# FFN up-projection weight sums: three of the four per-pair additions moved from the vector engine to GpSimd, interleaved with the squaring of hidden blocks

A Trainium2 kernel in raw Bass, reviewed for correctness before it was run.

## The reference

~~~python
import jax, jax.numpy as jnp
from jax import lax
import numpy as np
D_MODEL = 2048
BATCH = 1
SEQ = 256
DEPTH = 2
CHUNK = 64
N_MIXERS = 2
N_A = (DEPTH + N_MIXERS - 1) // N_MIXERS
N_B = DEPTH // N_MIXERS
NORM_EPS = 1e-6
SGU_BLOCK = 128
SGU_WIDTH = 2 * D_MODEL
SGU_GROUPS = 16
SGU_GROUP_DIM = SGU_WIDTH // SGU_GROUPS
MLA_HEADS = 16
Q_LORA_RANK = 448
KV_LORA_RANK = 512
QK_NOPE_DIM = 128
QK_ROPE_DIM = 64
V_HEAD_DIM = 128
MLA_WIDTH = MLA_HEADS * V_HEAD_DIM
ROPE_THETA = 10000.0
Q_BLOCK = 128
def rms_norm(x, g):
    xf = x.astype(jnp.float32)
    y = xf * lax.rsqrt(jnp.mean(xf * xf, axis=-1, keepdims=True) + NORM_EPS)
    return (y * g.astype(jnp.float32)).astype(x.dtype)
def layer_norm(x, g):
    xf = x.astype(jnp.float32)
    mu = jnp.mean(xf, axis=-1, keepdims=True)
    var = jnp.mean(jnp.square(xf - mu), axis=-1, keepdims=True)
    return ((xf - mu) * lax.rsqrt(var + NORM_EPS) * g.astype(jnp.float32)).astype(x.dtype)
def apply_rope(x, cos, sin):
    xf = x.astype(jnp.float32)
    x1, x2 = jnp.split(xf, 2, axis=-1)
    return jnp.concatenate([x1 * cos - x2 * sin, x1 * sin + x2 * cos], axis=-1).astype(x.dtype)
def sgu_mixer(h, w_in, norm_g, w_s, b_s, w_out):
    B, S, _ = h.shape
    u, v, z = jnp.split(h @ w_in, 3, axis=-1)
    u = jax.nn.gelu(u, approximate=False)
    v = layer_norm(jax.nn.gelu(v, approximate=False), norm_g)
    t_chunk = jnp.arange(SGU_BLOCK) // CHUNK
    mask = (t_chunk[None, :] <= t_chunk[:, None]).astype(w_s.dtype)
    w = w_s * mask[None]
    vb = v.reshape(B, S // SGU_BLOCK, SGU_BLOCK, SGU_GROUPS, SGU_GROUP_DIM)
    vm = jnp.einsum('gts,bnsgc->bntgc', w, vb) + b_s.T[:, :, None]
    y = u * vm.reshape(B, S, SGU_WIDTH) * jax.nn.silu(z)
    return y @ w_out
def chunk_causal_attention(q_nope, q_rope, k_nope, k_rope, v):
    B, S, H, _ = q_nope.shape
    nqb = S // Q_BLOCK
    scale = (QK_NOPE_DIM + QK_ROPE_DIM) ** -0.5
    k_chunk = jnp.arange(S) // CHUNK
    def to_blocks(t):
        return jnp.moveaxis(t.reshape(B, nqb, Q_BLOCK, *t.shape[2:]), 1, 0)
    def one_block(args):
        idx, qn, qr = args
        s = (jnp.einsum('bqhd,bkhd->bhqk', qn, k_nope)
             + jnp.einsum('bqhd,bkd->bhqk', qr, k_rope)).astype(jnp.float32) * scale
        q_chunk = (idx * Q_BLOCK + jnp.arange(Q_BLOCK)) // CHUNK
        mask = k_chunk[None, :] <= q_chunk[:, None]
        p = jax.nn.softmax(jnp.where(mask, s, -1e30), axis=-1).astype(v.dtype)
        return jnp.einsum('bhqk,bkhd->bqhd', p, v)
    out = lax.map(one_block, (jnp.arange(nqb), to_blocks(q_nope), to_blocks(q_rope)))
    return jnp.moveaxis(out, 0, 1).reshape(B, S, H, V_HEAD_DIM)
def mla_mixer(h, w_in, q_norm_g, kv_norm_g, w_uq, w_ukv, w_out):
    B, S, _ = h.shape
    o1 = Q_LORA_RANK
    o2 = o1 + KV_LORA_RANK
    o3 = o2 + QK_ROPE_DIM
    cq, ckv, k_rope, z = jnp.split(h @ w_in, [o1, o2, o3], axis=-1)
    q = (rms_norm(cq, q_norm_g) @ w_uq).reshape(B, S, MLA_HEADS, QK_NOPE_DIM + QK_ROPE_DIM)
    kv = (rms_norm(ckv, kv_norm_g) @ w_ukv).reshape(B, S, MLA_HEADS, QK_NOPE_DIM + V_HEAD_DIM)
    q_nope, q_rope = q[..., :QK_NOPE_DIM], q[..., QK_NOPE_DIM:]
    k_nope, v = kv[..., :QK_NOPE_DIM], kv[..., QK_NOPE_DIM:]
    pos = jnp.arange(S, dtype=jnp.float32)
    inv_freq = ROPE_THETA ** (-jnp.arange(0, QK_ROPE_DIM, 2, dtype=jnp.float32) / QK_ROPE_DIM)
    ang = pos[:, None] * inv_freq[None, :]
    cos, sin = jnp.cos(ang), jnp.sin(ang)
    q_rope = apply_rope(q_rope, cos[:, None, :], sin[:, None, :])
    k_rope = apply_rope(k_rope, cos, sin)
    o = chunk_causal_attention(q_nope, q_rope, k_nope, k_rope, v)
    y = o.reshape(B, S, MLA_WIDTH) * jax.nn.silu(z)
    return y @ w_out
def first_inputs(seed: int = 0) -> dict:
    key = jax.random.key(seed)
    ks = jax.random.split(key, 17)
    f32 = jnp.float32
    D = D_MODEL
    def nrm(k, shape, s):
        return jax.random.normal(k, shape, f32) * s
    def gain(k, shape):
        return 1.0 + 0.05 * jax.random.normal(k, shape, f32)
    mla_in_cols = Q_LORA_RANK + KV_LORA_RANK + QK_ROPE_DIM + MLA_WIDTH
    return {
        'x': nrm(ks[0], (BATCH, SEQ, D), 1.0),
        'c': nrm(ks[1], (BATCH, D), 1.0),
        'ada_w': nrm(ks[2], (DEPTH, D, 3 * D), 0.5 * D ** -0.5),
        'ada_b': nrm(ks[3], (DEPTH, 3 * D), 0.01),
        'pre_g': gain(ks[4], (DEPTH, D)),
        'post_g': gain(ks[5], (DEPTH, D)),
        'sgu_w_in': nrm(ks[6], (N_A, D, 3 * SGU_WIDTH), D ** -0.5),
        'sgu_norm_g': gain(ks[7], (N_A, SGU_WIDTH)),
        'sgu_w_s': nrm(ks[8], (N_A, SGU_GROUPS, SGU_BLOCK, SGU_BLOCK), SGU_BLOCK ** -0.5),
        'sgu_b_s': gain(ks[9], (N_A, SGU_GROUPS, SGU_BLOCK)),
        'sgu_w_out': nrm(ks[10], (N_A, SGU_WIDTH, D), SGU_WIDTH ** -0.5),
        'mla_w_in': nrm(ks[11], (N_B, D, mla_in_cols), D ** -0.5),
        'mla_q_norm_g': gain(ks[12], (N_B, Q_LORA_RANK)),
        'mla_kv_norm_g': gain(ks[13], (N_B, KV_LORA_RANK)),
        'mla_w_uq': nrm(ks[14], (N_B, Q_LORA_RANK, MLA_HEADS * (QK_NOPE_DIM + QK_ROPE_DIM)), Q_LORA_RANK ** -0.5),
        'mla_w_ukv': nrm(ks[15], (N_B, KV_LORA_RANK, MLA_HEADS * (QK_NOPE_DIM + V_HEAD_DIM)), KV_LORA_RANK ** -0.5),
        'mla_w_out': nrm(ks[16], (N_B, MLA_WIDTH, D), MLA_WIDTH ** -0.5),
    }
def first_block(x, c, ada_w, ada_b, pre_g, post_g, sgu_w_in, sgu_norm_g, sgu_w_s, sgu_b_s, sgu_w_out,
              mla_w_in, mla_q_norm_g, mla_kv_norm_g, mla_w_uq, mla_w_ukv, mla_w_out):
    cond = jax.nn.silu(c)
    for i in range(DEPTH):
        mod = cond @ ada_w[i] + ada_b[i]
        shift, scale, gate = jnp.split(mod, 3, axis=-1)
        h = rms_norm(x, pre_g[i]) * (1 + scale[:, None, :]) + shift[:, None, :]
        j = i // N_MIXERS
        if i % N_MIXERS == 0:
            y = sgu_mixer(h, sgu_w_in[j], sgu_norm_g[j], sgu_w_s[j], sgu_b_s[j], sgu_w_out[j])
        else:
            y = mla_mixer(h, mla_w_in[j], mla_q_norm_g[j], mla_kv_norm_g[j], mla_w_uq[j], mla_w_ukv[j], mla_w_out[j])
        x = x + gate[:, None, :] * rms_norm(y, post_g[i])
    return x
DEPTH_2 = 1
HG_HEADS = 8
HG_KDIM = 128
HG_VDIM = 128
HG_QF = HG_HEADS * HG_KDIM
HG_WIDTH = HG_HEADS * HG_VDIM
HG_CHUNK = 64
AT_HEADS = 16
AT_KV_HEADS = 2
AT_HEAD_DIM = 64
AT_GROUP = AT_HEADS // AT_KV_HEADS
AT_WIDTH = AT_HEADS * AT_HEAD_DIM
AT_KV_WIDTH = AT_KV_HEADS * AT_HEAD_DIM
WINDOW = 128
BLOCK = 128
D_FF = 4 * D_MODEL
EPS = 1e-6
SPLIT_SIZES = (HG_QF, HG_QF, HG_WIDTH, HG_WIDTH, AT_WIDTH, AT_KV_WIDTH, AT_KV_WIDTH, D_MODEL, D_MODEL)
D_IN = sum(SPLIT_SIZES)
def rmsnorm(x, g):
    xf = x.astype(jnp.float32)
    y = xf * lax.rsqrt(jnp.mean(xf * xf, axis=-1, keepdims=True) + EPS)
    return (y * g.astype(jnp.float32)).astype(x.dtype)
def alibi_slopes(n):
    return jnp.asarray(2.0 ** (-8.0 * (np.arange(n, dtype=np.float32) + 1.0) / n), dtype=jnp.float32)
def hgrn2(q, f_logit, i, lb):
    bsz, t_len, _ = q.shape
    n_chunks = t_len // HG_CHUNK
    c = HG_CHUNK
    lb = lb.astype(jnp.float32)
    qf = jax.nn.silu(q.astype(jnp.float32))
    fg = lb + (1.0 - lb) * jax.nn.sigmoid(f_logit.astype(jnp.float32))
    kf = 1.0 - fg
    logf = jnp.log(fg)
    def chunks(a, d):
        return a.reshape(bsz, n_chunks, c, HG_HEADS, d).transpose(0, 1, 3, 2, 4)
    q_c = chunks(qf, HG_KDIM)
    k_c = chunks(kf, HG_KDIM)
    g_c = chunks(logf, HG_KDIM)
    v_c = chunks(i.astype(jnp.float32), HG_VDIM)
    cum = jnp.cumsum(g_c, axis=3)
    ref = cum[:, :, :, c // 2 - 1:c // 2]
    a = jnp.einsum('bnhck,bnhsk->bnhcs', q_c * jnp.exp(cum - ref), k_c * jnp.exp(ref - cum))
    causal = jnp.tril(jnp.ones((c, c), dtype=bool))
    a = jnp.where(causal, a, 0.0)
    o_intra = jnp.einsum('bnhcs,bnhsv->bnhcv', a, v_c)
    last = cum[:, :, :, -1:]
    q_out = q_c * jnp.exp(cum)
    k_state = k_c * jnp.exp(last - cum)
    decay_last = jnp.exp(last[:, :, :, 0, :])
    def step(state, xs):
        qo, ks, vs, dl = xs
        o = jnp.einsum('bhck,bhkv->bhcv', qo, state)
        state = dl[..., None] * state + jnp.einsum('bhck,bhcv->bhkv', ks, vs)
        return state, o
    xs = (jnp.moveaxis(q_out, 1, 0), jnp.moveaxis(k_state, 1, 0),
          jnp.moveaxis(v_c, 1, 0), jnp.moveaxis(decay_last, 1, 0))
    s0 = jnp.zeros((bsz, HG_HEADS, HG_KDIM, HG_VDIM), jnp.float32)
    _, o_inter = lax.scan(step, s0, xs)
    o = o_intra + jnp.moveaxis(o_inter, 0, 1)
    return o.transpose(0, 1, 3, 2, 4).reshape(bsz, t_len, HG_HEADS, HG_VDIM)
def swa_sinks(q, k, v, sinks):
    bsz, t_len = q.shape[0], q.shape[1]
    nb = t_len // BLOCK
    qb = q.reshape(bsz, nb, BLOCK, AT_KV_HEADS, AT_GROUP, AT_HEAD_DIM)
    pad = jnp.zeros((bsz, BLOCK, AT_KV_HEADS, AT_HEAD_DIM), k.dtype)
    def band(a):
        ap = jnp.concatenate([pad, a], axis=1).reshape(bsz, nb + 1, BLOCK, AT_KV_HEADS, AT_HEAD_DIM)
        return jnp.concatenate([ap[:, :-1], ap[:, 1:]], axis=2)
    kb = band(k)
    vb = band(v)
    scale = AT_HEAD_DIM ** -0.5
    s = jnp.einsum('bnqhgd,bnkhd->bnhgqk', qb, kb).astype(jnp.float32) * scale
    qi = jnp.arange(BLOCK)[:, None]
    kj = jnp.arange(2 * BLOCK)[None, :]
    dist = qi + BLOCK - kj
    in_band = (dist >= 0) & (dist < WINDOW)
    blk = jnp.arange(nb)[:, None, None]
    valid = in_band[None] & ((blk > 0) | (kj[None] >= BLOCK))
    slopes = alibi_slopes(AT_HEADS)
    bias = -slopes[:, None, None] * dist.astype(jnp.float32)[None]
    s = s + bias.reshape(AT_KV_HEADS, AT_GROUP, BLOCK, 2 * BLOCK)[None, None]
    s = jnp.where(valid[None, :, None, None], s, -jnp.inf)
    sink = sinks.astype(jnp.float32).reshape(AT_KV_HEADS, AT_GROUP)[None, None, :, :, None, None]
    m = jnp.maximum(jnp.max(s, axis=-1, keepdims=True), sink)
    p = jnp.exp(s - m)
    p = p / (jnp.sum(p, axis=-1, keepdims=True) + jnp.exp(sink - m))
    o = jnp.einsum('bnhgqk,bnkhd->bnqhgd', p.astype(v.dtype), vb)
    return o.reshape(bsz, t_len, AT_WIDTH)
def second_inputs(seed: int = 0) -> dict:
    key = jax.random.key(seed)
    ks = jax.random.split(key, 14)
    f32 = jnp.float32
    L = DEPTH_2
    return {
        "x": jax.random.normal(ks[0], (BATCH, SEQ, D_MODEL), f32),
        "norm_mix": 1.0 + 0.1 * jax.random.normal(ks[1], (L, D_MODEL), f32),
        "w_in": jax.random.normal(ks[2], (L, D_MODEL, D_IN), f32) * D_MODEL ** -0.5,
        "lb_logits": 0.5 * jax.random.normal(ks[3], (L, HG_QF), f32),
        "hg_norm": 1.0 + 0.1 * jax.random.normal(ks[4], (L, HG_VDIM), f32),
        "q_norm": 1.0 + 0.1 * jax.random.normal(ks[5], (L, AT_HEAD_DIM), f32),
        "k_norm": 1.0 + 0.1 * jax.random.normal(ks[6], (L, AT_HEAD_DIM), f32),
        "sinks": 0.5 * jax.random.normal(ks[7], (L, AT_HEADS), f32),
        "w_hg_out": jax.random.normal(ks[8], (L, HG_WIDTH, D_MODEL), f32) * HG_WIDTH ** -0.5,
        "w_at_out": jax.random.normal(ks[9], (L, AT_WIDTH, D_MODEL), f32) * AT_WIDTH ** -0.5,
        "w_out": jax.random.normal(ks[10], (L, D_MODEL, D_MODEL), f32) * D_MODEL ** -0.5,
        "norm_ffn": 1.0 + 0.1 * jax.random.normal(ks[11], (L, D_MODEL), f32),
        "w_up": jax.random.normal(ks[12], (L, D_MODEL, D_FF), f32) * D_MODEL ** -0.5,
        "w_down": jax.random.normal(ks[13], (L, D_FF, D_MODEL), f32) * (0.5 * D_FF ** -0.5),
    }
def second_block(x, norm_mix, w_in, lb_logits, hg_norm, q_norm, k_norm, sinks,
              w_hg_out, w_at_out, w_out, norm_ffn, w_up, w_down):
    bsz, t_len, _ = x.shape
    lbp = jax.nn.softmax(lb_logits.astype(jnp.float32), axis=0)
    lower_bounds = jnp.cumsum(lbp, axis=0) - lbp[0:1]
    offsets = [int(v) for v in np.cumsum(SPLIT_SIZES)[:-1]]
    for l in range(DEPTH_2):
        h = rmsnorm(x, norm_mix[l])
        z = h @ w_in[l]
        hq, hf, hi, hgate, aq, ak, av, g_hg, g_at = jnp.split(z, offsets, axis=-1)
        o_hg = hgrn2(hq, hf, hi, lower_bounds[l]).astype(x.dtype)
        o_hg = rmsnorm(o_hg, hg_norm[l]) * jax.nn.silu(hgate.reshape(bsz, t_len, HG_HEADS, HG_VDIM))
        y_hg = o_hg.reshape(bsz, t_len, HG_WIDTH) @ w_hg_out[l]
        qa = rmsnorm(aq.reshape(bsz, t_len, AT_HEADS, AT_HEAD_DIM), q_norm[l])
        ka = rmsnorm(ak.reshape(bsz, t_len, AT_KV_HEADS, AT_HEAD_DIM), k_norm[l])
        va = av.reshape(bsz, t_len, AT_KV_HEADS, AT_HEAD_DIM)
        y_at = swa_sinks(qa, ka, va, sinks[l]) @ w_at_out[l]
        mixed = jax.nn.sigmoid(g_hg) * y_hg + jax.nn.sigmoid(g_at) * y_at
        x = x + mixed @ w_out[l]
        h2 = rmsnorm(x, norm_ffn[l])
        x = x + jnp.square(jax.nn.relu(h2 @ w_up[l])) @ w_down[l]
    return x
def setup_inputs(seed=0):
    out = dict(first_inputs(seed))
    for name, value in second_inputs(seed + 1).items():
        if name != "x":
            out[name + "_2"] = value
    return out
def reference(
    x, c, ada_w, ada_b, pre_g, post_g, sgu_w_in, sgu_norm_g, sgu_w_s, sgu_b_s, sgu_w_out,
    mla_w_in, mla_q_norm_g, mla_kv_norm_g, mla_w_uq, mla_w_ukv, mla_w_out, norm_mix_2, w_in_2,
    lb_logits_2, hg_norm_2, q_norm_2, k_norm_2, sinks_2, w_hg_out_2, w_at_out_2, w_out_2,
    norm_ffn_2, w_up_2, w_down_2,
):
    x = first_block(
        x, c, ada_w, ada_b, pre_g, post_g, sgu_w_in, sgu_norm_g, sgu_w_s, sgu_b_s, sgu_w_out,
        mla_w_in, mla_q_norm_g, mla_kv_norm_g, mla_w_uq, mla_w_ukv, mla_w_out,
    )
    return second_block(
        x, norm_mix_2, w_in_2, lb_logits_2, hg_norm_2, q_norm_2, k_norm_2, sinks_2, w_hg_out_2,
        w_at_out_2, w_out_2, norm_ffn_2, w_up_2, w_down_2,
    )
_drawn_inputs = setup_inputs
def setup_inputs(seed=0):
    import zlib
    import numpy as np
    out = dict(_drawn_inputs(seed))
    spreads = {}
    factors = {'ada_b': 2.765,
     'sgu_norm_g': 5.411,
     'sgu_b_s': 4.506,
     'mla_q_norm_g': 7.779,
     'mla_kv_norm_g': 3.465,
     'q_norm_2': 3.831,
     'k_norm_2': 5.216,
     'sinks_2': 27.317}
    for name, (base, spread) in spreads.items():
        noise = np.random.default_rng([zlib.crc32(name.encode()), seed]).standard_normal(out[name].shape)
        drawn = base * np.exp(spread * noise) if base else spread * noise
        out[name] = __import__('jax').numpy.asarray(drawn.astype(out[name].dtype))
    for name, factor in factors.items():
        out[name] = (out[name] * factor).astype(out[name].dtype)
    return out
~~~

## The kernel before

This version passed the check below.

Parts that the change does not touch are left out, as marked.

~~~python
from collections import namedtuple
from contextlib import ExitStack, contextmanager
import concourse.bass as bass
import numpy as np
from concourse import mybir
ALU = mybir.AluOpType
ACT = mybir.ActivationFunctionType
F32 = mybir.dt.float32
F32R = mybir.dt.float32r
BF16 = mybir.dt.bfloat16
U32 = mybir.dt.uint32
AX = mybir.AxisListType.X
P = 128
T = 2
S = 256
D = 2048
KT = D // P
W2 = 4096
NB = 512
EPS = 1e-6
RAWS = 4
CHUNKS = 4
CW = 1024
AHEAD = 3
LAND = 80
MLA_SCALE = (128 + 64) ** -0.5
NEG = -1e30
QK_HEADS = ((16, 18), (0, 8), (8, 16))
C_ID, C_TRI, C_ROPE, C_MASK, C_DIST, C_SLOPE, C_END = 0, 128, 256, 512, 896, 1280, 1296
A_C, A_PRE, A_POST, A_MIX, A_FFN, A_KVG, A_ROWS = 0, 16, 48, 80, 96, 112, 116
B_ADA, B_BS, B_QG, B_ROWS = 0, 96, 112, 116
# ... lines 32 to 71 left out
ADA_HEAD = 8
PHASES, PHASE_W, PHASE_A, LAST_A = 4, 12, 8, 4
U_FIRST, U_LAST = 64, 80
FIRST = PHASES * PHASE_W
MIXED, HEADS_W = 128, 137
PARTIAL = 2 * 3 * PHASE_W
STAGED = PARTIAL + 2 * 59
BEFORE_FFN = STAGED - 8 * 8
LAST_BANKS = 0
SPATIAL = (0, 4, 1, 5, 2, 6, 3, 7)
HEADS = 16
HEADS_C = 2 * HEADS_W
# ... lines 84 to 97 left out
PIECES = ((0, 0), (0, 1), (1, 0), (1, 1), (0, 2), (1, 2), (0, 3), (1, 3))
PAIRS = tuple((t, p) for t in range(2) for p in range(4)) + tuple((t, p) for p in range(4, 8) for t in range(2))
TILE_PAIRS = tuple((t, p) for t in range(2) for p in range(8))
# ... lines 101 to 112 left out
FFN_UNITS = tuple(("up", 0, p) for p in range(2)) + tuple(
    (kind, c - (kind == "down"), b) for c in range(1, 5)
    for kind, n_units in ((("up", 2), ("down", 4)) if c < 4 else (("down", 4),)) for b in range(n_units))
PAIR_CHUNKS = (("a", 1), ("p", 0), ("a", 0), ("p", 1), ("a", 0), ("p", 2), ("a", 1), ("p", 3), ("b", 1), ("p", 4), ("b", 0), ("p", 5), ("a", 0),
               ("q", 0), ("q", 1), ("q", 2), ("q", 3), ("q", 4), ("q", 5))
PAIR_SLABS = ("a", "p0", "b", "p1", "p2", "q0", "q1", "q2")
BLOCK_CHUNKS = tuple(("d", k) for k in range(8))
BLOCK_SLABS = ("d0", "d1", "d2", "d3")
FFN_CHUNK = 582
PAIR = len(PAIR_CHUNKS)
MIX_BANKS = ((2, 3, 0, 1), (0, 1, 2, 3))
TURN_AFTER = (6, 10, 14, 17)
# ... lines 125 to 149 left out
FFN_LOADS, FFN_PLACES = ffn_plan()
def build(nc, d, out):
    ctx = ExitStack()
    with ctx:
        def sb(name, shape, dt=F32):
            return ctx.enter_context(nc.sbuf_tensor(name, shape, dt))
        def sem(name):
            return ctx.enter_context(nc.semaphore(name))
# ... lines 158 to 172 left out
        a_hi = ctx.enter_context(nc.sbuf_tensor("a_hi", [P, KT, S], F32R, align_bytes=2 * CW))
        a_lo = ctx.enter_context(nc.sbuf_tensor("a_lo", [P, KT, S], F32R, align_bytes=2 * CW))
        hi = ctx.enter_context(nc.sbuf_tensor("hi", [P, CHUNKS, CW], F32R, align_bytes=2 * CW))
        lo = ctx.enter_context(nc.sbuf_tensor("lo", [P, CHUNKS, CW], F32R, align_bytes=2 * CW))
        x = sb("x", [P, T, D])
        v = sb("v", [P, T, W2])
        with nc.sbuf_tensor("y", [P, T, D], F32) as y:
            pass
        sum_hi = ctx.enter_context(nc.sbuf_tensor("sum_hi", [P, 4, 2, P], F32R))
        sum_lo = ctx.enter_context(nc.sbuf_tensor("sum_lo", [P, 4, 2, P], F32R))
# ... lines 183 to 189 left out
        with nc.sbuf_tensor("ws", [P, 16, P], F32) as ws, nc.sbuf_tensor("wt", [P, 16, P], F32) as wt, \
                nc.sbuf_tensor("gain", [P, W2], F32) as gain:
            xt = gain[:, :].rearrange("p (k s) -> p k s", k=KT)
        with ExitStack() as over:
            def ov(name, shape):
                return over.enter_context(nc.sbuf_tensor(name, shape, F32))
# ... lines 196 to 203 left out
            h_junk = over.enter_context(nc.sbuf_tensor("h_junk", [P, T, P], BF16))
# ... lines 205 to 211 left out
        b_hi = ctx.enter_context(nc.sbuf_tensor("b_hi", [P, KT, S], F32R, align_bytes=2 * CW))
        b_lo = ctx.enter_context(nc.sbuf_tensor("b_lo", [P, KT, S], F32R, align_bytes=2 * CW))
# ... lines 214 to 233 left out
        ps = ctx.enter_context(nc.psum_tensor("ps", [P, 8, NB], F32))
# ... lines 235 to 268 left out
        def load(sp, n, *parts):
            k = n.raw.base % RAWS
            sp.wait_ge(raw_free, n.raw.at(1))
            for place, source, adds in parts:
                sp.dma_start(place(raw[:, k, :]), source).then_inc(landed[k], adds)
            n.raw.base += 1
        def whole(kts=4, width=NB):
            return lambda s: s[:, 0:kts * width].rearrange("p (k n) -> p k n", k=kts)
        def sp_block(sp, n, w, col, k0=0, slabs=4, ada=None, half=0):
            for g in range(slabs):
                load(sp, n, (whole(), kslab(w, k0 + g, col), LAND))
# ... lines 280 to 288 left out
        def _(sp):
# ... lines 290 to 384 left out
            for slot, free, kind, c, b, s in FFN_LOADS:
# ... lines 386 to 390 left out
                else:
                    to, source = whole(), kslab(w_up, 1 + int(s[1]), c * D + b * 2 * NB + (s[0] == "q") * NB)
                sp.dma_start(to(raw[:, slot, :]), source).then_inc(landed[slot], LAND)
            o = out.rearrange("b (t p) n -> p (b t) n", p=P)
            for b in range(3):
                sp.wait_ge(stage_free, 2 + STAGED - 8 + 2 * (b + 1))
                sp.dma_start(o[:, :, b * NB:(b + 1) * NB], x[:, :, b * NB:(b + 1) * NB]).then_inc(stored, 16)
            for t, at in ((0, slice(D - NB, D)), (1, slice(D - NB, D - NB // 2))):
                sp.wait_ge(x_done, t + 1)
                sp.dma_start(o[:, t, at], x[:, t, at]).then_inc(stored, 16)
            sp.wait_ge(stored, 6 * 16)
        def raw_piece(place):
            s = raw[:, place.slot, :]
            if place.half is None:
# ... lines 405 to 408 left out
        def hi_planned(act, q):
            place = FFN_PLACES[q]
            act.wait_ge(landed[place.slot], place.landed)
            if place.item in (2, 4, 6, 12):
                act.wait_ge(w_mixed, 4 * place.pair + (2, 4, 6, 12).index(place.item) + 1)
            act.wait_ge(chunk_used, q + 1)
            nc.scalar.activation(by_rows(hi[:, q % CHUNKS, :]), raw_piece(place), ACT.Copy).then_inc(hi_ready, 1)
        def hi_next(act, n, ahead=AHEAD):
            q = n.chunk.base + ahead
# ... lines 418 to 421 left out
            if n.raw.turn is not None:
                here = n.raw.turn * (LAND // RAWS * n.raw.each) + here
            act.wait_ge(landed[r % RAWS], here)
            act.wait_ge(chunk_used, n.chunk.at(ahead + 1))
            nc.scalar.activation(hi[:, q % CHUNKS, :], raw[:, r % RAWS, q % 2 * CW:(q % 2 + 1) * CW],
# ... lines 427 to 432 left out
        def act_result(act, n, dst, func=ACT.Copy, aset=None, width=NB, normed=False):
# ... lines 434 to 436 left out
            for t in range(T):
                s = n.acc.base // 2 % 2 if aset is None else aset
                if dst is None:
                    act.wait_ge(stage_free, n.stg.at(t + 1))
                to = stage[:, t, :] if dst is None else dst(t)
                nc.scalar.activation(to, ps[:, 2 * s + t, 0:width], func, scale=rstd[:, t:t + 1] if normed else 1.0).then_inc(acc_free, 1)
# ... lines 443 to 468 left out
        def act_block_squares(act, n, src, b):
            act.wait_ge(stage_free, 2 + n.stg.base)
            for t in range(T):
                act.wait_ge(block_sq, n.bsq.at(1))
# ... lines 473 to 475 left out
        def act_pairs_squared(act, n, dst, src, raws=8):
            with turns(act, n, 2, raw=raws, chunk=16, acc=4, stg=0 if dst else 4, bsq=4) as i:
                for b in range(2):
# ... lines 479 to 481 left out
                    for t in range(T):
                        if dst is None:
                            act.wait_ge(stage_free, n.stg.at(t + 1))
                        else:
                            act.wait_ge(acc_free, n.acc.at(3 + t))
# ... lines 487 to 499 left out
        def act_squares(act, n, src, ready=None):
            for t in range(T):
# ... lines 502 to 504 left out
                if n.sq.base or t:
                    act.wait_ge(n_ss, n.sq.base + t)
                nc.scalar.activation(junk[:, 0:one.shape[-1]], one, ACT.Square, accum_out=ss[:, t:t + 1]).then_inc(n_ss, 1)
            n.sq.base += 2
        def act_root(act, n):
# ... lines 510 to 567 left out
        def act_mixed_pair(act, n, c, p, between=None, late=None):
            half, first = c % 2 * D + p * 2 * NB, n.chunk.base
            into = lambda t, second: v[:, t, half + second * NB:half + (second + 1) * NB]
            for s in range(PAIR):
# ... lines 572 to 578 left out
                if s in (13, 14):
                    t = s - 13
                    act.wait_ge(acc_free, n.acc.at(5 + t))
                    if t == 0:
                        act.wait_ge(n_rstd, n.nrm.base)
                    nc.scalar.activation(into(t, 0), into(t, 0), ACT.Relu, scale=rstd[:, t:t + 1]).then_inc(up_relu, 1)
                if between and s in between:
                    between[s]()
# ... lines 587 to 589 left out
            def second_block():
                for t in range(T):
                    act.wait_ge(acc_free, done + t)
                    nc.scalar.activation(into(t, 1), into(t, 1), ACT.Relu, scale=rstd[:, t:t + 1]).then_inc(up_relu, 1)
            return second_block
        @block.scalar
        def _(act):
# ... lines 597 to 627 left out
            def gelu(j):
                for t in range(T):
                    act.wait_ge(stage_free, 2 + PARTIAL - 2 * PHASE_W + 2 * j + t + 1)
                    place = v[:, t, j * NB:(j + 1) * NB] if j < 8 else y[:, t, (j - 8) * NB:(j - 7) * NB]
                    nc.scalar.activation(place, place, ACT.Gelu).then_inc(rounded, 1)
# ... lines 633 to 683 left out
            for b, banks in enumerate((0, 2, 0)):
# ... lines 685 to 687 left out
                for t in range(T):
                    act.wait_ge(stage_free, n.stg.at(t + 1))
                    act.wait_ge(block_sq, n.bsq.at(1))
                    nc.scalar.activation(block_junk[:, t * NB:(t + 1) * NB], y[:, t, b * NB:(b + 1) * NB], ACT.Square,
# ... lines 692 to 695 left out
            act_steps(act, n, 1)
            act.wait_ge(stage_free, n.stg.at(2))
            act.wait_ge(half_done, 1)
            act_tile_square(act, n, 0, 1)
# ... lines 700 to 850 left out
            for g in range(2):
# ... lines 852 to 855 left out
                act_result(act, n, lambda t: y[:, t, g * NB:(g + 1) * NB])
            def mixed_turn(half, i, first=False, last=False):
                for e in range(2):
                    act_steps(act, n, 2)
# ... lines 860 to 864 left out
                    nc.scalar.activation(w_es[:, :], w_nm[:, :], ACT.Exp,
                                         bias=rows[:, bass.ds(i * 2 + (256 + 8 * half + e), 1)]).then_inc(w_exped, 1)
                    act_steps(act, n, 2)
                    act.wait_ge(w_pv, n.swa.at(1))
# ... lines 869 to 908 left out
                act_steps(act, n, 1)
                act_result(act, n, lambda t: v[:, t, bass.ds(i * NB + half * D, NB)], ACT.Sigmoid)
            mixed_turn(0, 0, first=True)
            with turns(act, n, 3, raw=8, chunk=16, acc=4, swa=2, hg=1) as i:
# ... lines 913 to 948 left out
                    mixed(6)
                    act_steps(act, n, 1)
                    mixed(7)
                    act_steps(act, n, 3)
                act_result(act, n, None)
            def x_rooted():
                gained(7)
                act_block_squares(act, n, x, 3)
                act_root(act, n)
            hidden = lambda g: act_split(act, n, 1, a_hi[:, 2 * g:2 * g + 2, :], fresh=(g > 0))
            late = None
            for c in range(4):
                for p in range(2):
                    between = {s: (lambda g=4 * p + i: hidden(g)) for i, s in enumerate(TURN_AFTER)} if c else \
                        None if p else {3: lambda: gained(6), 5: x_rooted}
                    late = act_mixed_pair(act, n, c, p, between, late)
                if 0 < c < 3:
                    for b in range(4):
                        act_steps(act, n, 2)
                        if b == 0:
                            late()
                            late = None
                        act_steps(act, n, 6)
                        act_result(act, n, None)
            act_steps(act, n, 2)
            late()
            act_blocks_turning(act, n, b_hi, ACT.Copy, begun=2)
            for b in range(4):
                act_steps(act, n, 8, last=(b == 3))
                if b < 3:
                    act_result(act, n, None)
            assert n.stg.base == STAGED - 2
            act.wait_ge(x_done, 3)
            last = slice(D - NB // 2, D)
            act.dma_start(out.rearrange("b (t p) n -> p (b t) n", p=P)[:, 1, last], x[:, 1, last]).then_inc(stored, 16)
        def lo_planned(dve, q):
            place = FFN_PLACES[q]
            item, made = place.item, 4 * place.pair
            at = lambda half: raw_piece(place._replace(half=half))
            if item == 0:
                dve.wait_ge(landed[place.slot], place.landed)
                nc.vector.tensor_tensor(at(0), at(0), at(1), ALU.add).then_inc(w_mixed, 1)
            dve.wait_ge(hi_ready, q + 1)
            nc.vector.tensor_tensor(by_rows(lo[:, q % CHUNKS, :]), raw_piece(place), by_rows(hi[:, q % CHUNKS, :]).bitcast(F32),
                                    ALU.subtract).then_inc(lo_ready, 1)
            if item in (2, 3, 4):
                a = FFN_PLACES[q - item]
                b = FFN_PLACES[q - item + 8]
                a_at, b_at = (lambda half, p=p: raw_piece(p._replace(half=half)) for p in (a, b))
                if item == 2:
                    dve.wait_ge(landed[b.slot], b.landed)
                    nc.vector.tensor_tensor(a_at(0), a_at(0), b_at(0), ALU.add).then_inc(w_mixed, 1)
                elif item == 3:
                    dve.wait_ge(w_mixed, made + 2)
                    nc.vector.tensor_tensor(a_at(1), a_at(0), a_at(1), ALU.subtract).then_inc(w_mixed, 1)
                else:
                    nc.vector.tensor_tensor(a_at(0), a_at(0), b_at(1), ALU.add).then_inc(w_mixed, 1)
            if place.frees:
                nc.vector.memset(tick[:, place.slot:place.slot + 1], 0.0).then_inc(raw_free, 1)
        def lo_next(dve, n, ahead=AHEAD):
            q = n.chunk.base + ahead
            if q >= FFN_CHUNK:
                return lo_planned(dve, q)
            r = raw_of(q)
            dve.wait_ge(hi_ready, n.chunk.at(ahead + 1))
            nc.vector.tensor_tensor(lo[:, q % CHUNKS, :], raw[:, r % RAWS, q % 2 * CW:(q % 2 + 1) * CW],
                                    hi[:, q % CHUNKS, :].bitcast(F32), ALU.subtract).then_inc(lo_ready, 1)
            if q % 2:
                raw_done(dve, n)
        def raw_done(dve, n):
            k = n.raw.base % RAWS
            nc.vector.memset(tick[:, k:k + 1], 0.0).then_inc(raw_free, 1)
            n.raw.base += 1
        def then(dve, n, ins):
            ins.then_inc(dv_step, 1)
            n.dv.base += 1
            dve.wait_ge(dv_step, n.dv.at())
        def ada_sum(dve, n, a, out=acc, chains=(ps[:, 6, :], acc_b[:, :])):
            k = n.raw.base % RAWS
            here = LAND * (n.raw.base // RAWS + 1)
            if n.raw.turn is not None:
                here = n.raw.turn * (LAND // RAWS * n.raw.each) + here
            dve.wait_ge(landed[k], here)
            for j in range(4):
                w, c = raw[:, k, j * NB:(j + 1) * NB], cond[:, 4 * a + j:4 * a + j + 1]
                to = chains[j % 2]
                if a or j >= 2:
                    dve.wait_ge(dv_step, n.dv.at(-1))
                    ins = nc.vector.scalar_tensor_tensor(out=out[:, :] if a == j == 3 else to, in0=w, scalar=c, in1=to, op0=ALU.mult, op1=ALU.add)
                else:
                    if n.sums.base:
                        dve.wait_ge(ada_acc, n.sums.at())
                    ins = nc.vector.tensor_scalar(to, w, c, None, ALU.mult)
                ins.then_inc(dv_step, 1)
                n.dv.base += 1
            if a == 3:
                dve.wait_ge(dv_step, n.dv.at())
                nc.vector.tensor_tensor(out[:, :], chains[0], out[:, :], ALU.add).then_inc(ada_acc, 1)
                n.sums.base += 1
            raw_done(dve, n)
        def ada_keep(dve, n, layer, col, bank=7, at=0):
            dve.wait_ge(ada_summed, n.ada.at(1))
# ... lines 1051 to 1074 left out
        def dve_split(dve, n, groups, hi_to, lo_to, w=P, scale=None, bank0=4):
            for g in range(groups):
# ... lines 1077 to 1079 left out
                if scale is None:
                    ins = nc.vector.tensor_tensor(lo_to[0:w, k:k + 2, :], bank.rearrange("p (k s) -> p k s", k=2),
                                                  hi_to[0:w, k:k + 2, :].bitcast(F32), ALU.subtract)
                else:
                    for e in range(2):
                        ins = nc.vector.scalar_tensor_tensor(out=lo_to[0:w, k + e, :], in0=bank[:, e * S:(e + 1) * S], scalar=scale(k + e),
                                                             in1=hi_to[0:w, k + e, :].bitcast(F32), op0=ALU.mult, op1=ALU.subtract)
                ins.then_inc(t_lo, 1)
                n.tg.base += 1
        def dve_split_modulated(dve, n, groups, hi_to, lo_to, scale, shift):
            def rest(g):
                dve.wait_ge(t_hi, g + 1)
                k = 2 * (g - first)
                nc.vector.tensor_tensor(lo_to[:, k:k + 2, :], tf[:, g % 2, :].rearrange("p (k s) -> p k s", k=2),
                                        hi_to[:, k:k + 2, :].bitcast(F32), ALU.subtract).then_inc(t_lo, 1)
            first = n.tg.base
            for g in range(first, first + groups):
# ... lines 1097 to 1184 left out
        def dve_mixed_pair(dve, n, c, p, between=None):
# ... lines 1186 to 1190 left out
            for s in range(PAIR):
                lo_next(dve, n)
                n.chunk.base += 1
                if s == 5:
                    dve.wait_ge(chunk_used, used + 4)
                    dve.wait_ge(p1_kept, pair + 1)
                    then(dve, n, nc.vector.tensor_tensor(shared, b6, first_kept, ALU.subtract))
                    then(dve, n, nc.vector.tensor_tensor(shared_12, b5, shared, ALU.add))
# ... lines 1199 to 1210 left out
            nc.vector.tensor_tensor(into(0, 1), b11, first_kept, ALU.add).then_inc(acc_free, 1)
            nc.vector.tensor_tensor(into(1, 1), b21, shared, ALU.subtract).then_inc(acc_free, 1)
            n.acc.base += 4
        def keep_gate(dve, layer):
# ... lines 1215 to 1220 left out
        def _(dve):
# ... lines 1222 to 1248 left out
            def split(p):
                n.kept.base += 2
                for g in range(2 * p, 2 * p + 2):
                    dve.wait_ge(t_hi, g + 1)
                    nc.vector.tensor_tensor(a_lo[:, 2 * g:2 * g + 2, :], tf[:, g % 2, :].rearrange("p (k s) -> p k s", k=2),
                                            a_hi[:, 2 * g:2 * g + 2, :].bitcast(F32), ALU.subtract).then_inc(t_lo, 1)
                    n.tg.base += 1
            def stats(j):
# ... lines 1257 to 1509 left out
            then(dve, n, nc.vector.tensor_scalar(rows[:, 128:192], rows[:, 128:192], 0.125, None, ALU.mult))
            nc.vector.tensor_tensor(oml, lb, lb, ALU.subtract).then_inc(lb_diff, 1)
            dve_steps(dve, n, 5)
            dve.wait_ge(lb_exp, 1)
# ... lines 1514 to 1619 left out
            queries = n.acc.base + 4
            def mixed_turn(half, i, first=False, last=False):
                for e in range(2):
                    dve_steps(dve, n, 1)
# ... lines 1624 to 1708 left out
            def x_sums():
# ... lines 1710 to 1713 left out
                then(dve, n, nc.vector.tensor_tensor(sums[:, 1], a11, sums[:, 0], ALU.subtract))
                nc.vector.tensor_tensor(sums[:, 3], a12, sums[:, 1], ALU.subtract).then_inc(x_mixed, 1)
            def x_sums_lo():
                dve.wait_ge(x_mixed_hi, 1)
                nc.vector.tensor_tensor(sum_lo[:, :, :, :], sums[:, :, :, :], sum_hi[:, :, :, :].bitcast(F32), ALU.subtract).then_inc(x_mixed_lo, 1)
            for b in range(4):
                if b:
# ... lines 1721 to 1750 left out
            banks = LAST_BANKS
            dve.wait_ge(stage_free, 2 + STAGED - 8)
            for t, c0, c1 in ((0, 0, NB), (1, 0, NB // 2), (1, NB // 2, NB)):
                if t == 0:
# ... lines 1755 to 1759 left out
        def pool_take(pool, n, op):
            for t in range(T):
                pool.wait_ge(acc_free, n.acc.at(5 + t))
                pool.wait_ge(stage_free, n.stg.at(2))
                op(t).then_inc(stage_free, 1)
                n.stg.base += 1
            n.acc.base += 2
        def pool_pairs(pool, n, n_turns, op):
            with turns(pool, n, n_turns, acc=4, stg=4) as i:
                for b in range(2):
                    pool_take(pool, n, lambda t: op(t, lambda base: bass.ds(i * (2 * NB) + (base + b * NB), NB)))
        def tt(out_, a, b, op):
            return nc.gpsimd.tensor_tensor(out_, a, b, op)
        @block.gpsimd
        def _(pool):
# ... lines 1775 to 1777 left out
            pool.sem_inc(acc_free, 4)
            pool.sem_inc(stage_free, 2)
            for first in (ada_kept, m_pv, h_done, w_scored):
                pool.sem_inc(first, 1)
# ... lines 1782 to 1789 left out
            def gained(k):
                g = SPATIAL[k]
                for t in range(T):
                    pool.wait_ge(ln_scaled, 2 * k + t + 1)
                    piece = v[:, t, g * NB:(g + 1) * NB]
                    tt(piece, piece, gain[:, g * NB:(g + 1) * NB], ALU.mult).then_inc(ln_done, 1)
            n.acc.base = 2 * PHASE_W
            for p in range(1, PHASES):
                for j in range(PHASE_W):
                    place = lambda t: v[:, t, j * NB:(j + 1) * NB] if j < 8 else y[:, t, (j - 8) * NB:(j - 7) * NB]
                    pool_take(pool, n, lambda t: tt(place(t), place(t), stage[:, t, :], ALU.add))
                    if p == 3 and j == 10:
                        pool.wait_ge(gain_landed, 16)
                        gained(0)
            gained(1)
            for b in range(4):
# ... lines 1806 to 1812 left out
                for t in range(T):
                    tt(v[:, t, c], v[:, t, c], y[:, t, c], ALU.mult).then_inc(vu_done, 1)
                pool.wait_ge(vu_done, 2 * b + 2)
                pool_take(pool, n, lambda t: tt(v[:, t, c], v[:, t, c], stage[:, t, :], ALU.mult))
            for k in range(2):
                pool_pairs(pool, n, 2, lambda t, at: tt(v[:, t, at(D)], v[:, t, at(D)], stage[:, t, :], ALU.mult))
            n.acc.base += 6
            def gate(n, cols):
                pool.wait_ge(block_sq, n.bsq.at(4))
                for t in range(T):
                    tt(y[:, t, cols()], y[:, t, cols()], v[:, 0, cols()], ALU.mult).then_inc(y_gated, 1)
                n.bsq.base += 2
            pool.wait_ge(gate_kept, 1)
            for b in range(3):
                at = slice(b * NB, (b + 1) * NB)
                pool_take(pool, n, lambda t: tt(y[:, t, at], y[:, t, at], stage[:, t, :], ALU.add))
                gate(n, lambda: at)
            n.bsq.base += 2
            n.acc.base += 4
            n.acc.base += 4
            for g in range(4):
                pool.wait_ge(acc_free, n.acc.at(6))
                pool.wait_ge(m_out, 2 + 8 * (g + 1))
                for t in range(T):
                    o = v[:, t, D + g * NB:D + (g + 1) * NB]
                    tt(o, o, v[:, t, g * NB:(g + 1) * NB], ALU.mult).then_inc(y_ready, 1)
                n.acc.base += 2
            n.acc.base += 8 + 6
            pool.wait_ge(gate_kept, 2)
            for b in range(3):
                gate(n, lambda: slice(b * NB, (b + 1) * NB))
            n.bsq.base += 2
            pool.wait_ge(q_turned, 1)
            nc.gpsimd.memset(h_a[:, :, :], 0.0).then_inc(h_a_zero, 1)
            pool.wait_ge(lb_ready, 1)
            for half in range(2):
                pool.wait_ge(q_kept, (3, 5)[half])
                with turns(pool, n, 4, swa=2, hg=1, po=1, acc=4) as i:
                    pool.wait_ge(w_scored, n.swa.at(1))
                    nc.gpsimd.tensor_copy(qt_cur[:, :], qt_all[:, bass.ds(i + 4 * half, 1), :].rearrange("p a s -> p (a s)")).then_inc(q_cur, 1)
                    n.swa.base += 2
                    cols = bass.ds(i * P + half * 512, P)
                    wide = lambda a: a.unsqueeze(1).broadcast_to([P, T, P])
                    pool.wait_ge(h_in, 3 * n.hg.at() + 1)
                    tt(h_f[:, :, :], h_f[:, :, :], wide(oml[:, cols]), ALU.mult).then_inc(po_step, 1)
                    n.po.base += 1
                    pool.wait_ge(po_step, n.po.at())
                    tt(h_f[:, :, :], h_f[:, :, :], wide(lb[:, cols]), ALU.add).then_inc(h_fg, 1)
                    pool.wait_ge(h_fg, n.hg.at(1))
                    tt(h_k[:, :, :], ones[:, :].unsqueeze(1).broadcast_to([P, T, P]), h_f[:, :, :], ALU.subtract).then_inc(h_kf, 1)
                    pool.wait_ge(h_in, 3 * n.hg.at() + 3)
                    tt(h_gate[:, :, :], h_gate[:, :, :], wide(rows[:, 0:P]), ALU.mult).then_inc(h_gn, 1)
                    n.hg.base += 1
                    n.acc.base += 4
            for b in range(4):
                c, e = slice(b * NB, (b + 1) * NB), slice(D + b * NB, D + (b + 1) * NB)
                pool_take(pool, n, lambda t: tt(v[:, t, c], v[:, t, c], stage[:, t, :], ALU.mult))
                pool_take(pool, n, lambda t: tt(v[:, t, e], v[:, t, e], stage[:, t, :], ALU.mult))
                pool.wait_ge(stage_free, n.stg.at(2))
                for t in range(T):
                    tt(v[:, t, c], v[:, t, c], v[:, t, e], ALU.add).then_inc(y_ready, 1)
            add_x = lambda t, at: tt(x[:, t, at(0)], x[:, t, at(0)], stage[:, t, :], ALU.add)
            pool_pairs(pool, n, 2, add_x)
            for c in range(5):
                if c < 4:
                    for b in range(4):
                        for t in range(T):
                            pool.wait_ge(up_relu, 8 * c + 2 * b + t + 1)
                            one = v[:, t, c % 2 * D + b * NB:c % 2 * D + (b + 1) * NB]
                            tt(one, one, one, ALU.mult).then_inc(stage_free, 1)
                    n.stg.base += 8
                    n.acc.base += 8
                if 0 < c < 4:
                    pool_pairs(pool, n, 2, add_x)
            for b in range(3):
                pool_take(pool, n, lambda t: add_x(t, lambda base: slice(b * NB, (b + 1) * NB)))
        def three(out_, x_hi, x_lo, w_hi, w_lo, start, stop, weights_first=False):
            mm = nc.tensor.matmul
            if weights_first:
                mm(out_, w_hi, x_hi, start=start, stop=False)
                mm(out_, w_hi, x_lo, start=False, stop=False)
                return mm(out_, w_lo, x_hi, start=False, stop=stop)
            mm(out_, x_hi, w_hi, start=start, stop=False)
            mm(out_, x_hi, w_lo, start=False, stop=False)
            return mm(out_, x_lo, w_hi, start=False, stop=stop)
        def pe_chunk(pe, n, x2, s, k0, kts, width, first, last):
            c = n.chunk.base % CHUNKS
            pe.wait_ge(hi_ready, n.chunk.at(1))
            for t in range(T):
                for j in range(kts):
                    w = slice(j * (CW // kts), j * (CW // kts) + width)
                    for x, begins in ((x2[0], first and j == 0), (x2[1], False)):
                        nc.tensor.matmul(ps[:, 2 * s + t, 0:width], x[:, k0 + j, t * P:(t + 1) * P], hi[:, c, w], start=begins, stop=False)
            pe.wait_ge(lo_ready, n.chunk.at(1))
            for t in range(T):
                for j in range(kts):
                    w = slice(j * (CW // kts), j * (CW // kts) + width)
                    ins = nc.tensor.matmul(ps[:, 2 * s + t, 0:width], x2[0][:, k0 + j, t * P:(t + 1) * P], lo[:, c, w],
                                           start=False, stop=last and j == kts - 1)
            ins.then_inc(chunk_used, 1)
            n.chunk.base += 1
        def pe_block(pe, n, x2, kts=KT, k0=0, step=2, width=NB, extra=None, place=lambda k: k, ends=True):
            pe.wait_ge(acc_free, n.acc.at(2))
            s = n.acc.base // 2 % 2
            for c in range(kts // step):
                pe_chunk(pe, n, x2, s, place(k0 + c * step), step, width, c == 0, ends and (c + 1) * step == kts)
                if extra and c in extra:
                    extra[c]()
            n.acc.base += 2
        def pe_mixed(pe, n, bank, left, begins, ends):
            c = n.chunk.base % CHUNKS
            parts = [slice(j * NB, (j + 1) * NB) for j in range(2)]
            pe.wait_ge(hi_ready, n.chunk.at(1))
            for j, w in enumerate(parts):
                nc.tensor.matmul(ps[:, bank, :], left(j)[0], hi[:, c, w], start=begins and j == 0, stop=False)
                nc.tensor.matmul(ps[:, bank, :], left(j)[1], hi[:, c, w], start=False, stop=False)
            pe.wait_ge(lo_ready, n.chunk.at(1))
            for j, w in enumerate(parts):
                ins = nc.tensor.matmul(ps[:, bank, :], left(j)[0], lo[:, c, w], start=False, stop=ends and j == 1)
            ins.then_inc(chunk_used, 1)
            n.chunk.base += 1
        def pe_mixed_pair(pe, n, x2, p, between=None):
            b11, b21, b5, b6 = MIX_BANKS[p]
            own = lambda k, t: lambda j: tuple(a[:, k + j, t * P:(t + 1) * P] for a in x2)
            summed = lambda i: lambda j: (sum_hi[:, i, j, :], sum_lo[:, i, j, :])
            pair = FFN_PLACES[n.chunk.base].pair
            def then_between(s):
                if between and s in between:
# ... lines 1941 to 1956 left out
            pe_chunk(pe, n, x2, 3, 10, 2, NB, False, False)
            pe.wait_ge(p1_kept, pair + 1)
            pe_mixed(pe, n, b11, own(2, 0), True, False)
            then_between(8)
# ... lines 1961 to 1984 left out
        def pe_turn(pe, n, groups, src, w=P, modulated=False, wait=True):
            for g in range(groups):
                if g >= 2 and modulated:
                    pe.wait_ge(t_kept, n.kept.base - 1)
                elif g >= 2:
                    pe.wait_ge(t_lo, n.tg.base - 1)
                n.kept.base += int(modulated)
# ... lines 1992 to 2007 left out
        def pe_blocks_turning(pe, n, x2, src, ready, ada=False, stays=False, more=False):
            for b in range(4):
                def group(e, b=b):
                    g = 2 * b + e
                    pe.wait_ge(stage_free, 2 + ready + 2 * (b + 1))
                    if n.tg.base >= 2:
                        pe.wait_ge(t_lo, n.tg.base - 1)
# ... lines 2015 to 2024 left out
        def pe_tile_chunk(pe, n, x2, s, k0, kts, width, t, ahead, begins, ends):
# ... lines 2026 to 2030 left out
            for j, w in enumerate(parts):
                nc.tensor.matmul(out_, x2[0][:, k0 + j, rows_], hi[:, c, w], start=begins and j == 0, stop=False)
                nc.tensor.matmul(out_, x2[1][:, k0 + j, rows_], hi[:, c, w], start=False, stop=False)
            pe.wait_ge(lo_ready, n.chunk.at(ahead + 1))
            for j, w in enumerate(parts):
                ins = nc.tensor.matmul(out_, x2[0][:, k0 + j, rows_], lo[:, c, w], start=False, stop=ends and j == kts - 1)
# ... lines 2037 to 2066 left out
        def _(pe):
            n = Counts()
            mm = nc.tensor.matmul
            A, B = (a_hi, a_lo), (b_hi, b_lo)
# ... lines 2071 to 2174 left out
            for c in range(2):
                pe.wait_ge(lo_ready, n.chunk.at(1))
                k = n.chunk.base % CHUNKS
                for j in range(8):
# ... lines 2179 to 2183 left out
            def keys(g):
                pe.wait_ge(t_lo, n.tg.base)
                pe.wait_ge(m_v_kept, 2 * g)
                pe.wait_ge(lo_ready, n.chunk.at(2))
                c = n.chunk.base
                for j in range(4):
# ... lines 2190 to 2199 left out
            def query(h):
                pe.wait_ge(m_qn_kept, h)
                pe.wait_ge(m_roped, h)
                pe.wait_ge(lo_ready, n.chunk.at(1))
                c = n.chunk.base % CHUNKS
                for q, o in ((0, ps[:, 4, 0:S]), (P, ps[:, 4, S:2 * S])):
# ... lines 2206 to 2316 left out
            def all_heads_turned():
                pe.wait_ge(h_done, 1 + 8)
                for g in range(4):
                    turned_head(g, cols(y))
            def mixed_turn(half, last=False):
                def w_scores(e):
                    if e == 0:
                        pe.wait_ge(q_cur, n.hg.at(1))
                    r = slice(64 * e, 64 * e + 64)
                    mm(ps[:, 4, 0:P], qt_cur[r, 0:P], kt_all[r, half, 0:P], start=True, stop=True)
                    mm(ps[:, 4, P:3 * P], qt_cur[r, P:S], kt_all[r, half, :], start=True, stop=True).then_inc(w_scored, 1)
                def w_turn():
                    pe.wait_ge(w_exped, 3 * n.swa.at(1))
# ... lines 2330 to 2418 left out
            def hidden(c, ready, g):
                pe.wait_ge(stage_free, 2 + BEFORE_FFN + ready + 2 * (g // 2 + 1))
                pe.wait_ge(t_lo, n.tg.base - 1)
                for e in range(2):
# ... lines 2423 to 2441 left out
INPUTS = ["x", "c", "ada_w", "ada_b", "pre_g", "post_g", "sgu_w_in", "sgu_norm_g", "sgu_w_s", "sgu_b_s", "sgu_w_out",
# ... lines 2443 to 2445 left out
def kernel(**inputs):
# ... lines 2447 to 2453 left out
    for name, a in arrays.items():
        d[name[3:]] = nc.dram_tensor(name, a.shape, mybir.dt.from_np(a.dtype), kind="ExternalInput").ap()
    out = nc.dram_tensor("out", (1, S, D), F32, kind="ExternalOutput").ap()
# ... lines 2457 to 2460 left out
~~~

## The change

Each pair of the FFN up projection uses weight sums built in place in the raw slab `a`, from slabs `a` and `b`. The vector engine keeps the first sum and the `lo` remainders, while GpSimd takes the other three sums in `weights_mixed(pair)`, which offloads the busier engine. The GpSimd queue interleaves these sums with the squaring of hidden blocks, so that each pair's sums are issued before any wait that depends on that pair. A new wait at item 10 holds slab `b` until GpSimd has finished with it.

~~~diff
--- before.py
+++ after.py
@@ -990,20 +990,10 @@
                 nc.vector.tensor_tensor(at(0), at(0), at(1), ALU.add).then_inc(w_mixed, 1)
             dve.wait_ge(hi_ready, q + 1)
             nc.vector.tensor_tensor(by_rows(lo[:, q % CHUNKS, :]), raw_piece(place), by_rows(hi[:, q % CHUNKS, :]).bitcast(F32),
                                     ALU.subtract).then_inc(lo_ready, 1)
-            if item in (2, 3, 4):
-                a = FFN_PLACES[q - item]
-                b = FFN_PLACES[q - item + 8]
-                a_at, b_at = (lambda half, p=p: raw_piece(p._replace(half=half)) for p in (a, b))
-                if item == 2:
-                    dve.wait_ge(landed[b.slot], b.landed)
-                    nc.vector.tensor_tensor(a_at(0), a_at(0), b_at(0), ALU.add).then_inc(w_mixed, 1)
-                elif item == 3:
-                    dve.wait_ge(w_mixed, made + 2)
-                    nc.vector.tensor_tensor(a_at(1), a_at(0), a_at(1), ALU.subtract).then_inc(w_mixed, 1)
-                else:
-                    nc.vector.tensor_tensor(a_at(0), a_at(0), b_at(1), ALU.add).then_inc(w_mixed, 1)
+            if item == 10:
+                dve.wait_ge(w_mixed, made + 4)
             if place.frees:
                 nc.vector.memset(tick[:, place.slot:place.slot + 1], 0.0).then_inc(raw_free, 1)
         def lo_next(dve, n, ahead=AHEAD):
             q = n.chunk.base + ahead
@@ -1872,15 +1862,36 @@
                 for t in range(T):
                     tt(v[:, t, c], v[:, t, c], v[:, t, e], ALU.add).then_inc(y_ready, 1)
             add_x = lambda t, at: tt(x[:, t, at(0)], x[:, t, at(0)], stage[:, t, :], ALU.add)
             pool_pairs(pool, n, 2, add_x)
+            pair_at = [q for q in sorted(FFN_PLACES) if FFN_PLACES[q].item == 0]
+            def weights_mixed(pair):
+                q = pair_at[pair]
+                a, b = FFN_PLACES[q], FFN_PLACES[q + 8]
+                a_at, b_at = (lambda half, p=p: raw_piece(p._replace(half=half)) for p in (a, b))
+                pool.wait_ge(landed[b.slot], b.landed)
+                pool.wait_ge(lo_ready, q + 3)
+                tt(a_at(0), a_at(0), b_at(0), ALU.add).then_inc(w_mixed, 1)
+                pool.wait_ge(w_mixed, 4 * pair + 2)
+                tt(a_at(1), a_at(0), a_at(1), ALU.subtract).then_inc(w_mixed, 1)
+                pool.wait_ge(lo_ready, q + 5)
+                tt(a_at(0), a_at(0), b_at(1), ALU.add).then_inc(w_mixed, 1)
+            def squared(c, b):
+                for t in range(T):
+                    pool.wait_ge(up_relu, 8 * c + 2 * b + t + 1)
+                    one = v[:, t, c % 2 * D + b * NB:c % 2 * D + (b + 1) * NB]
+                    tt(one, one, one, ALU.mult).then_inc(stage_free, 1)
             for c in range(5):
                 if c < 4:
-                    for b in range(4):
-                        for t in range(T):
-                            pool.wait_ge(up_relu, 8 * c + 2 * b + t + 1)
-                            one = v[:, t, c % 2 * D + b * NB:c % 2 * D + (b + 1) * NB]
-                            tt(one, one, one, ALU.mult).then_inc(stage_free, 1)
+                    for p in range(2):
+                        weights_mixed(2 * c + p)
+                        if p:
+                            squared(c, 1)
+                        elif c == 1:
+                            squared(0, 3)
+                        squared(c, 2 * p)
+                    if c:
+                        squared(c, 3)
                     n.stg.base += 8
                     n.acc.base += 8
                 if 0 < c < 4:
                     pool_pairs(pool, n, 2, add_x)
~~~

## The check

The check is the build for the chip, then a run in the instruction-level simulator with its race detector on. The run must end, and the outputs must be finite and agree with the reference within bounds. The ways it can end:

A. it passes
B. a data race: two accesses to the same memory (SBUF, PSUM or DRAM) that nothing orders, a PSUM bank conflict among them
C. a semaphore race: a wait that different increments can meet, or an increment or clear that is not ordered with a wait and can change what the wait sees
D. deadlock or hang: instructions wait on each other for ever, whether the build finds the cycle, the simulator stops, or the run times out
E. NaN or inf turns up in an output or on the way
F. wrong values: finite, but they differ from the reference by more than the check allows
G. a read of memory that was never written or still holds another tile's data, or an access out of bounds
H. the build refuses the kernel: no space, an operand or instruction that the hardware rules do not allow, or a check of the builder such as low-precision accumulation
I. the chip stops the program with an error

## The review, before the run

**Data in slab `a`.** Chunk `q+i` finishes its `lo` at `lo_ready` = q+i+1.
- The first GpSimd sum overwrites `a(0)` after `pool.wait_ge(lo_ready, q + 3)`, so item 2's `lo` is done. That `lo` waited for `hi_ready`, so ACT's read is done too.
- Item 2's `hi` waited for `w_mixed` at 4·pair+1, so the vector engine's item 0 sum is also complete.
- The second sum overwrites `a(1)`. Its earlier readers are item 0's `hi`, `lo` and sum, all before q+3. Its read of the new `a(0)` is covered by `pool.wait_ge(w_mixed, 4 * pair + 2)`.
- The third sum overwrites `a(0)` after `lo_ready` q+5, so both readers of item 4 are done.
- Later readers are gated in `hi_planned`: items 4, 6 and 12 wait for made+2, +3 and +4. The matching `lo` follows through `hi_ready`.

**Least trusted place.** The second sum reads `a(0)` and the third writes it, with no completion wait on the second. This is a write after a read, on one queue and the same partitions. The Trainium skill's GPSIMD Engine Reference warns about reading partitions that another core wrote in the preceding instruction. Here each core touches only its own partitions, in order. The passing version had the same pattern on the vector engine: item 2's `lo` read `a(0)` and the next instruction overwrote it.

**Slab `b`.** GpSimd waits `landed[b.slot]` for the value the vector engine used before. `b` is last used as a chunk at item 10. There `dve.wait_ge(w_mixed, made + 4)` stands before the `raw_free` increment, so no new DMA reaches the slot or its semaphore early. `a` is last used at item 12, whose `hi` already waits for made+4. Item 8 still gets its landing wait through ACT.

**`w_mixed` with two incrementing engines.** Each pair adds 1 (vector) + 3 (GpSimd) = 4. The vector increment precedes the GpSimd ones through `lo_ready` q+3. The next pair's vector increment comes after item 10's wait for made+4. Increments 3 and 4 are in order on one queue, as the `stage_free` increments of the squares already were.

**GpSimd queue order.** The trace is wm0, s(0,0), wm1, s(0,1), s(0,2), wm2, s(0,3), s(1,0), wm3, s(1,1), s(1,2), s(1,3), down 0, wm4, and so on. Each square occurs once. The order of squares and of `stage_free` increments is unchanged, and so are the `stg` and `acc` totals.

**Deadlock.**
- ACT reaches item 4 of a pair at step 1 and needs that pair's first sum.
- Before wm1, GpSimd needs only s(0,0), from the ReLU at steps 13 and 14 of pair 0.
- Before wm2 it needs s(0,2), from pair 1.
- Before wm3 it needs s(0,3), the late block handled in pair 2, and s(1,0).
- Before wm4 it needs down 0's last result, which ACT emits before pair 4 starts.
- Before wm0 it needs the output projection's last `act_result`, also emitted earlier.
- A late block s(c,1), or s(0,3), comes after the sums of the pair in whose ACT steps it is produced. For c ≥ 1, s(c,3) comes from the down phase, before the next sums.
- PE's transposes need squares 0 and 1 of c=0 in pair 2, both ahead of wm2. They need squares 2 and 3 in pair 3, both ahead of wm3.

**Indices.** `pair_at` lists item 0 of each up pair. Down chunks cannot carry item 0, since `lo_planned` would already have mixed them. The eight entries match `2 * c + p`, and q+8 is item 8, the first `b` chunk.

**Legality and numerics.** The operands are SBUF slices of the same shapes as before. The fp32 operations and their order are unchanged. No PSUM operand reaches GpSimd.

Chances: A 88, B 4, C 2, D 3, E 0.5, F 1, G 0.5, H 1, I 0.

Forecast: A.

## The result

The version passed the check. It also gave the right result on a Trainium2 chip.

## An earlier try

An earlier version of this change deadlocked:

~~~text
DeadlockException: Deadlock detected!
simulate(): machine quiescent with 48 timeline(s) still parked — deadlock:
  core 0 I-11062: parked on SemWait { wait: SyncWait { sync_type: semaphore, id: 214, ant_name: Some("up_relu"), wait_mode: sem_ge_imm, wait_value: Some(7), wait_reg: None }, receive_overhead_ns: 35 }
  core 0 I-11064: parked on DeviceAcquire { device: Engine { engine: Pool, component: WAIT_STAGE }, role: OTHER, parts: DeviceParts { mask: 65535, mode: 0 } }
  core 0 I-11066: parked on DeviceAcquire { device: Engine { engine: Pool, component: WAIT_STAGE }, role: OTHER, parts: DeviceParts { mask: 65535, mode: 0 } }
  core 0 I-1369: parked on SemWait { wait: SyncWait { sync_type: semaphore, id: 104, ant_name: Some("raw_free"), wait_mode: sem_ge_imm, wait_value: Some(409), wait_reg: None }, receive_overhead_ns: 0 }
  core 0 I-20871: parked on DeviceAcquire { device: Engine { engine: PE, component: WAIT_STAGE }, role: OTHER, parts: DeviceParts { mask: 65535, mode: 0 } }
  core 0 I-20871: parked on SemWait { wait: SyncWait { sync_type: semaphore, id: 105, ant_name: Some("hi_ready"), wait_mode: sem_ge_imm, wait_value: Some(625), wait_reg: None }, receive_overhead_ns: 29 }
[cut]
~~~

From that version to this one:

~~~diff
--- before.py
+++ after.py
@@ -1880,20 +1880,23 @@
                     pool.wait_ge(up_relu, 8 * c + 2 * b + t + 1)
                     one = v[:, t, c % 2 * D + b * NB:c % 2 * D + (b + 1) * NB]
                     tt(one, one, one, ALU.mult).then_inc(stage_free, 1)
             for c in range(5):
                 if c < 4:
                     for p in range(2):
                         weights_mixed(2 * c + p)
                         if p:
                             squared(c, 1)
+                        elif c == 1:
+                            squared(0, 3)
                         squared(c, 2 * p)
-                    squared(c, 3)
+                    if c:
+                        squared(c, 3)
                     n.stg.base += 8
                     n.acc.base += 8
                 if 0 < c < 4:
                     pool_pairs(pool, n, 2, add_x)
             for b in range(3):
                 pool_take(pool, n, lambda t: add_x(t, lambda base: slice(b * NB, (b + 1) * NB)))
         def three(out_, x_hi, x_lo, w_hi, w_lo, start, stop, weights_first=False):
             mm = nc.tensor.matmul
             if weights_first:
~~~

## Which parts matter

Each of these was run through the same check:

- the change without its part at lines 994 to 1005 (from `if item in (2, 3, 4):`) of the kernel before: failed with a data race ("RaceCondition: Single-core race (core 0) / READ(raw) without proper synchronization with prior op WRITE(raw) which is DVE instruction #2101, but this READ is only synchronized with DVE instructions through #2100. / Prior Instruction I-9401 : DVE TensorTensor wait:S[raw_landed1]>=7840 out=[dt.float32@raw_set+6144:[[8192, 128], [1024, 2], [1, 512]]] in=[dt.float32@raw_set+6144:[[8192, 128], [1024, 2], [1, 512]], dt.float32@raw_set+2048:[[8192, 128], [1024, 2], [1, 512]]] op=AluOpType.add  update:S[w_mixed]++1")
- the change without its part at lines 1876 to 1882 (from `for c in range(5):`) of the kernel before: deadlocked ("DeadlockException: Deadlock detected! / simulate(): machine quiescent with 60 timeline(s) still parked — deadlock: /   core 0 I-11036: parked on SemWait { wait: SyncWait { sync_type: semaphore, id: 214, ant_name: Some("up_relu"), wait_mode: sem_ge_imm, wait_value: Some(1), wait_reg: None }, receive_overhead_ns: 35 }")

## Why

**Order of the GpSimd queue.** This is the riskiest place, and the earlier try decides it.

The earlier try ran `squared(c, 3)` at the end of every `c`. For `c` = 0 that put it in front of `weights_mixed(2)`. The log parks an instruction on `up_relu` at 7. In `8 * c + 2 * b + t + 1`, that is `c` = 0, `b` = 3, `t` = 0.

On ACT, that increment comes from the second block of pair 1. There are no down blocks at `c` = 0 (`if 0 < c < 3`), so this `late` is carried into the call for pair 2.

PE is parked on `hi_ready` at 625, which is chunk 624. Pair 2 starts at 582 + 2·19 = 620, so chunk 624 is its item 4. Its `hi` waits for `w_mixed` at 4·2 + 2 = 10, and that increment is the first sum of `weights_mixed(2)`.

So in code order GpSimd has `squared(0, 3)` first and `weights_mixed(2)` second, while ACT has item 4's `hi` first and the late ReLU second. GpSimd waited for the late ReLU and ACT for the sum, so neither moved. ACT's own parked wait is cut from the log, and the step that calls `late` is left out, so this half is inferred from the counts.

This version moves the square behind the sums with `elif c == 1: squared(0, 3)`. For `c` ≥ 1 the late square may stay at the end, because ACT calls `late()` in the down phase, before the next pair. `squared(c, 1)` likewise follows `weights_mixed(2 * c + 1)`.

**Who makes the sums.** Each pair must give `w_mixed` exactly four increments, one from the vector engine and three from GpSimd.
- With the old squaring loop, `weights_mixed` was never called. The run deadlocked with a wait on `up_relu` at 1.

**Overwrites in slab `a`.** `pool.wait_ge(lo_ready, q + 3)` puts the first sum behind item 2's `lo`, and through it behind item 2's `hi` and the item 0 sum. `pool.wait_ge(lo_ready, q + 5)` puts the third sum behind both readers of item 4. A count one lower in either wait would let the sum overwrite `a(0)` while the vector engine reads it (not run).

Later readers stay gated by `act.wait_ge(w_mixed, 4 * place.pair + (2, 4, 6, 12).index(place.item) + 1)`.

**Release of slab `b`.** ACT's in-order queue already puts item 10's `hi` behind item 6's, which waits for made + 3. That covers the first two sums but not the third, which reads `b_at(1)`. `dve.wait_ge(w_mixed, made + 4)` closes this before the `raw_free` increment. Without it a new load could land under the third sum (not run).

**Not settled.** The first left-out run drops the item 10 wait together with the removal of the sums, so no run tests that wait alone. The third sum overwrites `a(0)`, which the second reads, and only GpSimd queue order separates them. The detector accepted this.

## On a chip

This version gave the right result on a Trainium2 chip. A simulator pass by itself leaves open the third GpSimd sum, which overwrites `a(0)` with no completion wait on the second sum that reads it. The Trainium skill's "GPSIMD Engine Reference" says each core serves its own 16 partitions and finishes its share of one instruction before starting the next, which supports this same-partition order.

## The review in hindsight

The forecast was right. The step that decided it was the deadlock trace: "A late block s(c,1), or s(0,3), comes after the sums of the pair in whose ACT steps it is produced." That is the property the earlier try lacked. The review also spelled out the queue as "wm2, s(0,3), s(1,0), wm3", which shows the square on the correct side.

It named the third sum's overwrite of `a(0)` as the place of least trust. The chance for deadlock was only 3, though queue order is where the earlier try failed. It would have been the better candidate.

One gap is small. The review said that the item 10 wait holds `b`, but not what was already ordered without it. Item 6's `hi` wait covers the first two sums, so the new wait exists for the third sum's read of `b(1)`.

## What to carry to other kernels

When work moves onto another engine's in-order queue, write that queue out beside the queue of the engine that consumes its results. For each wait already on it, check that the awaited increment does not lie behind a result queued after that wait. Look hardest at the first and last trips, where a deferred block can be carried into the next unit: in the earlier try one square ahead of the next pair's sums stopped the whole kernel. Move the work completely, since leaving it on both engines raced and leaving it on neither deadlocked.
